# A change to a kernel

A Trainium2 kernel in raw Bass. Each change is traced through the code before it is run; then its result is given, and at the end why.

## The inputs

From the reference program:

~~~python
D_MODEL = 1024
BATCH = 1
SEQ = 512
DEPTH = 1
D_MIX = D_MODEL
DN_WIDTH = D_MIX // 2
DN_HEAD_K = 128
DN_HEAD_V = 128
DN_HEADS = DN_WIDTH // DN_HEAD_V
CONV_WIDTH = 4
CHUNK = 64
DF_WIDTH = D_MIX - DN_WIDTH
DF_HEAD_QK = 64
DF_HEAD_V = 2 * DF_HEAD_QK
DF_HEADS = DF_WIDTH // DF_HEAD_V
Q_BLOCK = 128
EPS = 1e-6
DN_QK = DN_HEADS * DN_HEAD_K
DN_V = DN_HEADS * DN_HEAD_V
DF_QK = DF_HEADS * 2 * DF_HEAD_QK
DF_V = DF_HEADS * DF_HEAD_V
COL_SIZES = (DN_QK, DN_QK, DN_V, DN_V, DN_HEADS, DN_HEADS, DF_QK, DF_QK, DF_V, DF_V)
IN_COLS = sum(COL_SIZES)
COL_OFFSETS = tuple(int(o) for o in np.cumsum(COL_SIZES)[:-1])
N_META = 16
D_FF = 2816
RET_HEADS = 4
RET_DK = 256
RET_DV = 512
RET_CHUNK = 128
ATT_HEADS = 8
ATT_DH = 128
IDX_HEADS = 8
IDX_DH = 64
TOPK_MAX = 256
DSA_QBLOCK = 32
ROPE_THETA = 10000.0
RET_QK = RET_HEADS * RET_DK
RET_V = RET_HEADS * RET_DV
ATT_W = ATT_HEADS * ATT_DH
IDX_Q = IDX_HEADS * IDX_DH
D_IN = sum(IN_SPLITS)
_drawn_inputs = setup_inputs
def setup_inputs(seed=0):
    out = dict(first_inputs(seed))
    for name, value in second_inputs(seed + 1).items():
        if name != "x":
            out[name + "_2"] = value
    return out
def setup_inputs(seed=0):
    import zlib
    import numpy as np
    out = dict(_drawn_inputs(seed))
    spreads = {}
    factors = {'q_gain': 2.765,
     'k_gain': 3.041,
     'lambda_q1': 8.0,
     'lambda_k1': 8.0,
     'lambda_k2': 21.64,
     'df_out_gain': 2.93,
     'ffn1_norm_2': 5.893,
     'mix_norm_2': 4.23,
     'ffn2_norm_2': 7.811,
     'final_norm_2': 8.269,
     'lambda_q2': 3.98}
    for name, (base, spread) in spreads.items():
        noise = np.random.default_rng([zlib.crc32(name.encode()), seed]).standard_normal(out[name].shape)
        drawn = base * np.exp(spread * noise) if base else spread * noise
        out[name] = __import__('jax').numpy.asarray(drawn.astype(out[name].dtype))
    for name, factor in factors.items():
        out[name] = (out[name] * factor).astype(out[name].dtype)
    return out
~~~

## The kernel

This version passes the check below. Parts that the changes do not touch are left out, as marked.

~~~python
from contextlib import ExitStack
import numpy as np
import concourse.bass as bass
from concourse import mybir
F32 = mybir.dt.float32
F32R = mybir.dt.float32r
ALU = mybir.AluOpType
ACT = mybir.ActivationFunctionType
AX = mybir.AxisListType
P = 128
D = 1024
KD = D // P
T = 512
M = 16
TT = M + T
HALF = TT // 2
TQ = slice(M, TT)
NQ = T // P
# ... lines 19 to 25 left out
DF_STEPS = DF_H * NQ
CH = 64
# ... lines 28 to 39 left out
RING = 4
LO_PIECES = 4
# ... lines 42 to 60 left out
        for key in aside_results(point):
# ... lines 62 to 110 left out
        for key, blocks in done_beside(s):
            add(key, blocks)
    for key, blocks in done_beside(IX_STEPS):
# ... lines 114 to 119 left out
        for key, blocks in filled(2 * s):
# ... lines 121 to 123 left out
        for key, blocks in filled(2 * s + 1):
# ... lines 125 to 167 left out
def norms_after(j):
    return (2 * (j - 9), 2 * (j - 9) + 1) if j >= 9 else ()
POINTS = 18
ASIDE_DENSE = [("dqk", 0), ("dqk", 4)] + [("dz", j) for j in range(4)] + [("dv", 1)] + \
    [("dqk", j + c) for j in range(1, 4) for c in (0, 4)] + [("z", j) for j in range(4)]
DF_START = 2 * POINTS
SHARE = [2, 2, 1] + [1, 2] * 5 + [1, 2, 2, 2, 2]
FIRST_POINT = -2
STRETCHES = [(8, -2, -2), (6, -1, -1), (82, 0, 38), (16, 39, 46), (16, 47, 54), (32, 55, 70)]
LAST_POINT = DF_START + 2 * (DF_STEPS - 1) + 8
def aside_units():
    return [(key, u) for key in ASIDE_DENSE for u in range(32 if key[0] == "dv" else 8)]
def dense_points():
    units, points = aside_units(), []
    for count, first, last in STRETCHES:
# ... lines 183 to 188 left out
    assert len(points) == len(units)
# ... lines 190 to 194 left out
def aside_blocks(p):
    ends = [at for at, (key, u) in zip(DENSE_POINTS, ASIDE_UNITS) if u % 8 == 7]
    return sum(at < p for at in ends)
# ... lines 198 to 205 stand in the diff
    p = dense_done(("dqk", i)) + 1
    return p + 1 if (p + 1) % POINTS == POINTS - 1 else p
def norm_at(p, stage):
    return [i for i in range(8) if norm_point(i) + stage == p]
def df_at(p, late):
    s, odd = divmod(p - DF_START, 2)
    s -= late
    return s if 0 <= s < DF_STEPS else None
def aside_results(p):
    keys = [k for key in ASIDE_DENSE if dense_done(key) == p for k in ([("dv", 0), key] if key[0] == "dv" else [key])]
# ... lines 216 to 224 left out
SQUARES_VECTOR = 4
WARMING = 4
ATT_STEPS = ATT_H * NQ
PAIR_STEPS = 2 * NQ
# ... lines 229 to 237 left out
def att_head(s):
    pair, j, _ = att_step(s)
# ... lines 240 to 246 left out
    for key, _ in projection_keys(g):
# ... lines 248 to 257 left out
def done_beside(s):
    units, keys = beside(s), dict(projection_keys(0))
    last = {u[0]: u for u in projection_units(0)}
    return [(u[0], keys[u[0]]) for u in units if u == last[u[0]]]
def fill_places():
    units, complete = {}, {}
    for g in range(ATT_H // 2):
        todo = projection_units(g + 1)
        cost, places, before = sum(u[3] for u in todo), 2 * PAIR_STEPS, 0
        for u in todo:
            at = 2 * PAIR_STEPS * g + before * places // cost
# ... lines 269 to 279 left out
PLACE = {}
FREE = {}
_bank, _count, _main, _delta, _first = {}, {}, 1, 0, 0
for _key, _ in RESULTS:
# ... lines 284 to 287 left out
    elif _key in ASIDE_DENSE:
        _p = {("dv", 1): (2, 2), ("dqk", 4): (0, 1), ("dz", 1): (0, 1), ("dz", 3): (0, 1), ("dqk", 5): (2, 1)}.get(_key, (4, 1))
    elif _key in [("ho", i) for i in LATE_HEADS]:
# ... lines 291 to 293 left out
    elif _key[0] in ("qkv", "ab", "ab_t"):
# ... lines 295 to 301 left out
    elif _key in (("rq", 0, 0), ("rq", 0, 1)):
        _p = (_key[2], 1)
    elif _key[0] in ("aq", "ak", "av", "AS", "AP", "AV"):
# ... lines 305 to 318 left out
    elif _key[0] in ("PT", "PV"):
# ... lines 320 to 328 left out
BLOCK = {}
# ... lines 330 to 332 left out
    BLOCK[_key] = _b
# ... lines 334 to 336 left out
    elif _key[0] in ("dv", "rv"):
        READY[_key] = ("used", _b + 4)
    elif _key[0] in ("hn", "ho"):
# ... lines 340 to 344 left out
BLOCKS = _b
BLOCKS_PADDED = -(-BLOCKS // RING) * RING
CONST = {}
def constants():
# ... lines 349 to 364 left out
    out, at = [], 0
    for name, m in parts.items():
        CONST[name] = (at, at + m.shape[1])
# ... lines 368 to 370 left out
N_CONST = constants().shape[1]
CAUSAL = CONST["causal"][0]
N_KEPT = CONST["causal"][1]
# ... lines 374 to 399 left out
class Own:
    def __init__(self, engine, sem):
        self.engine, self.sem, self.count, self.last = engine, sem, 0, None
    def own(self, ins):
        self.count += 1
        ins.then_inc(self.sem, 1)
        self.last = (self.sem, self.count)
    def sig(self, ins, sem, value):
        ins.then_inc(sem, 1)
        self.last = (sem, value)
    def sync(self):
        self.engine.wait_ge(*self.last)
def build(nc, w_dram, x_dram, meta_dram, const_dram, small_dram, rot_dram, dec_dram, out_dram):
    with ExitStack() as ctx:
        def sb(name, shape, dt=F32, scope=ctx):
            return scope.enter_context(nc.sbuf_tensor(name, shape, dt))
        def sem(name):
            return ctx.enter_context(nc.semaphore(name))
        w_raw = [sb(f"w_raw{i}", [P, 1024]) for i in range(RING)]
# ... lines 419 to 427 stand in the diff
        psum = [ctx.enter_context(nc.psum_tensor(f"slot{i}", [P, 1024], F32)) for i in range(SLOTS)]
        with ExitStack() as scope:
            x_hi = sb("x_hi", [P, KD, TT], F32R, scope)
            x_lo = sb("x_lo", [P, KD, TT], F32R, scope)
        with ExitStack() as scope:
            att_hi = sb("att_hi", [P, ATT_H, T], F32R, scope)
            att_lo = sb("att_lo", [P, ATT_H, T], F32R, scope)
        with ExitStack() as scope:
            relu = [sb(f"relu{i}", [P, 2, T], F32, scope) for i in range(2)]
        with ExitStack() as scope:
            yr = sb("yr", [P, KD, T], F32, scope)
            y_hi = sb("y_hi", [P, 4, T], F32R, scope)
            y_lo = sb("y_lo", [P, 4, T], F32R, scope)
        sb("x_area", [P, 2, KD * TT])
        with ExitStack() as scope:
            fb = lambda name, shape, dt=F32, scope=scope: sb(name, shape, dt, scope)
# ... lines 444 to 449 stand in the diff
                mixed_lo = fb("mixed_lo", [P, KD, T], F32R, after)
            state0 = fb("state", [P, 4, P])
            work = [fb(f"dn_{name}", [P, 4, P]) for name in DN_WORK[:-2]]
            work += [x[:, 0:T].rearrange("p (h c) -> p h c", h=4) for x in xt]
            Sx = [[fb(f"score{i}{c}", [P, T]) for c in range(2)] for i in range(2)]
            Pm = [Sx[i][0] for i in range(2)]
            PTs = fb("prob_t", [P, T])
            sz = qkv[:, 4:12, 0:2 * P].rearrange("p (a j) t -> p a j t", a=2)
            mx = [fb(f"mx{i}", [P, 2]) for i in range(2)]
            sums_ = [fb(f"sum{i}", [P, 2]) for i in range(2)]
            ab = fb("ab", [P, NQ, 8])
            tA = fb("tA", [P, NQ, 4])
            tB = fb("tB", [P, NQ, 4])
            beta = fb("beta", [P, NQ, 4])
            g = fb("g", [P, NQ, 4])
            g_chunk = fb("g_chunk", [P, 2, NQ, 4])
            nea = fb("nea", [P, 4])
            sm = fb("sm", [P, 4, NQ, 4])
# ... lines 468 to 473 stand in the diff
            f_lo = sb("f_lo", [P, KF, TT], F32R, scope)
        with ExitStack() as mix:
            mb = lambda name, shape, dt=F32, scope=mix: sb(name, shape, dt, scope)
            x2_hi = mb("x2_hi", [P, KD, TT], F32R)
            x2_lo = mb("x2_lo", [P, KD, TT], F32R)
            with ExitStack() as scope:
# ... lines 480 to 522 left out
        s_small = sem("small_loaded")
        s_const = sem("const_loaded")
# ... lines 525 to 527 left out
        s_hi = sem("w_hi_made")
        s_half = sem("first_half_block_loaded")
        s_halfhi = sem("first_half_block_hi_made")
        s_warm = sem("warming_tile_set")
        s_lo = sem("w_lo_made")
        s_used = sem("w_block_used")
        s_res = sem("result_ready")
        s_evac = {p: sem(f"evac_bank{p[0]}_{p[1]}") for p in sorted({(a, b) for a, b, _ in PLACE.values()})}
# ... lines 536 to 541 stand in the diff
        s_rsd = sem("rs_used")
        s_xt = sem("xt_made")
        s_uhi = sem("unscaled_x_hi_made")
        s_ulo = sem("unscaled_x_lo_made")
# ... lines 546 to 584 left out
        rv_lo, rvm = y_lo, const[:, CAUSAL:N_KEPT]
        rst_lo = y_hi[:].rearrange("p a c -> p (a c)")
        def ret_scores(buffer, kt):
# ... lines 588 to 593 stand in the diff
            return halves(slot(key)[:])[:, :, 0:HALF]
        def evac_in(key, g):
            s_, v = evac_at(key)
            return s_, v + g
# ... lines 598 to 603 stand in the diff
        def wait_result(eng, key):
            kind, value = READY[key]
            eng.wait_ge({"used": s_used, "summed": s_sqd, "result": s_res}[kind], value)
        def evac_at(key):
            bank, n, count = PLACE[key]
            return s_evac[bank, n], count
        def wait_evac(eng, key):
            eng.wait_ge(*evac_at(key))
        def slot(key):
            bank, n, _ = PLACE[key]
# ... lines 614 to 617 left out
        def heads(ap):
            return ap.rearrange("p (h c) -> p h c", h=4)
# ... lines 620 to 623 left out
        def _(sp):
# ... lines 625 to 631 left out
            sp.dma_start(const[:, CAUSAL:N_KEPT], const_dram[:, CAUSAL:N_KEPT]).then_inc(s_small, 16)
            sp.dma_start(const1[:], const_dram[:, N_KEPT:N_CONST]).then_inc(s_small, 16)
            sp.dma_start(h[:, :, 0:M], meta_dram).then_inc(s_small, 16)
            with sp.Fori(1, BLOCKS_PADDED // RING) as i:
                for j in range(RING):
                    sp.wait_ge(s_lo, i * (RING * LO_PIECES) + LO_PIECES * (j + 1 - RING))
# ... lines 638 to 642 left out
        def _(act):
            A = Own(act, s_a)
            made = {"w": 0, "sq": 0, "rs": 0, "x": 0, "table": None}
            def w_split(upto):
                while made["w"] < min(upto + 1, BLOCKS_PADDED):
# ... lines 648 to 651 left out
                    nc.scalar.activation(w_hi[b % RING][:], w_raw[b % RING][:], ACT.Copy).then_inc(s_hi, 1)
                    made["w"] += 1
            def ahead(key, blocks=1):
# ... lines 655 to 670 stand in the diff
                if made["table"] != LN_EXP:
                    nc.scalar.preload_act_table_set(LN_EXP)
                    made["table"] = LN_EXP
# ... lines 674 to 676 left out
                if w == T:
                    src, dst = slot(key)[:, 0:T], rs0 if key == ("norm", 0) else rs[r % 2][:, 0:T]
                else:
                    src = slot(key)[:].rearrange("p (a c) -> p a c", a=2)[:, :, 0:HALF]
                    dst = rs[r % 2][:].rearrange("p (a c) -> p a c", a=2)
# ... lines 682 to 692 left out
            def copy_out(key, dst, func=ACT.Copy, w=T):
                wait_result(act, key)
                src = slot(key)[:, 0:w] if w != TT else ps_all(key)
                A.sig(nc.scalar.activation(halves(dst) if w == TT else dst, src, func), *evac_at(key))
            def ffn(i, c0):
# ... lines 698 to 701 left out
                act.wait_ge(s_sqd, made["sq"] - KD)
                def w_next(b, g, per):
# ... lines 704 to 706 left out
                    nc.scalar.activation(w_hi[b % RING][:], w_raw[b % RING][:], ACT.Copy).then_inc(s_hi, 1)
                made["table"] = None
                def pair(g, first):
                    for j in range(2):
# ... lines 711 to 714 left out
                        nc.scalar.activation(square[j][:, 0:width], square[j][:, 0:width], ACT.Silu).then_inc(s_fsilu, 1)
                        w_next(b0 + 2 * (first + j) + 1, g, 4)
                        act.wait_ge(s_xt, g * 2 + (m0 + first + j + 1))
                        nc.scalar.activation(f_hi[:, g * 2 + (first + j), c0:TT], xt[j][:, c0:TT], ACT.Copy).then_inc(s_xhi, 1)
# ... lines 719 to 725 left out
                if i == 1:
                    for j in range(KD + 1):
                        if j < KD:
                            w_split(b1 + 3 * j + RING - 1)
                        if j:
                            wait_evac(act, ("down", i, j - 1))
                            nc.scalar.activation(x_hi[:, j - 1, :], h[:, j - 1, :], ACT.Copy, scale=sml("mix_gain", j - 1)).then_inc(s_uhi, 1)
                        if j < KD:
                            w_split(b1 + 3 * j + 2 + RING - 1)
                else:
                    for j in range(KD - 1):
                        w_split(b1 + 3 * j + 3 + RING - 1)
                        act.wait_ge(s_acc, SQUARES_BEFORE_LAST + 2 * j + 1)
                        nc.scalar.activation(h[:, j, TQ], h[:, j, TQ], ACT.Copy, scale=sml("final_gain", j)).then_inc(s_gained, 1)
# ... lines 740 to 748 left out
            act.dma_start(const[:, 0:CAUSAL], const_dram[:, 0:CAUSAL]).then_inc(s_const, 16)
# ... lines 750 to 752 left out
            for k in range(KD):
                if k % 2 == 0:
                    act.wait_ge(s_x[k // 2], 16)
                nc.scalar.activation(mixed_hi[:, k, :], h[:, k, TQ], ACT.Copy, scale=sml("norm_gain", k)).then_inc(s_uhi, 1)
                if k == 0:
                    act.wait_ge(s_half, 16)
                    nc.scalar.activation(w_hi[0][:, 0:512], w_raw[0][:, 0:512], ACT.Copy).then_inc(s_halfhi, 1)
                elif k == 1:
                    act.wait_ge(s_raw[0], 16)
                    nc.scalar.activation(w_hi[0][:, 512:1024], w_raw[0][:, 512:1024], ACT.Copy).then_inc(s_hi, 1)
                    made["w"] = 1
                elif k == KD - 1:
                    w_split(2)
# ... lines 766 to 771 stand in the diff
            srcs = [qkv[:, j, :] for j in range(8)]
            for j in range(8):
                key = ("qkv", j)
                ahead(key)
                wait_evac(act, key)
                A.sig(nc.scalar.activation(qkv[:, j, :], qkv[:, j, :], ACT.Silu), s_silu, j + 1)
                if j >= 3:
                    x_high(1, j - 3, M)
            ahead(("qkv", 8))
            x_high(1, 5, M)
            A.sync()
            squares(srcs[0:2])
            for j in range(9, 13):
                ahead(("qkv", j) if j < 12 else ("ab",))
                for i in norms_after(j):
                    rsqrt(("hn", i), 1.0, T)
                    squares(srcs[i + 2:i + 3])
# ... lines 789 to 794 stand in the diff
            A.sync()
            A.own(nc.scalar.activation(tA[:], tA[:], ACT.Ln, bias=1.0))
            A.sig(nc.scalar.activation(nea[:], sml("a_log", 0, 4), ACT.Exp), s_da, 1)
            made["table"] = None
            for j in range(8, 12):
                A.own(nc.scalar.activation(qkv[:, j, :], qkv[:, j, :], ACT.Silu))
            w_split(BLOCK[ASIDE_DENSE[0]] + RING - 1)
# ... lines 802 to 809 left out
            def aside():
# ... lines 811 to 814 left out
                for key in ASIDE_DENSE:
                    if dense_done(key) == p:
                        name, j = key
                        if name == "dv":
                            for i in range(2):
                                wait_result(act, ("dv", i))
# ... lines 821 to 824 left out
                        src, dst = slot(key)[:, 0:T], (dsz if name == "dz" else dqk)[:, j % 8, :]
                        if name == "z":
                            src, dst = src.rearrange("p (a t) -> p a t", a=2), sz[:, :, j, :]
# ... lines 828 to 881 left out
            for n in range(NQ):
# ... lines 883 to 894 left out
                A.sig(nc.scalar.activation(u[:].rearrange("p h c -> p (h c)"), slot(("u", n))[:, 0:T], ACT.Copy), *evac_at(("u", n)))
                for _ in range(4):
                    aside()
                wait_result(act, ("o", n))
                A.sig(nc.scalar.activation(qkv[:, 0:4, n * P:n * P + P], heads(slot(("o", n))[:, 0:T]), ACT.Copy), *evac_at(("o", n)))
                aside()
# ... lines 901 to 909 stand in the diff
            rsqrt(("ho", 7), 1.0 / P, T)
            made["table"] = None
            for j in range(4):
# ... lines 913 to 928 left out
            def rotate(key, half, w, heads=None):
# ... lines 930 to 933 left out
                else:
                    act.wait_ge(s_sqd, made["sq"] - KD)
# ... lines 936 to 946 left out
            for j in range(4):
# ... lines 948 to 950 left out
                if j == 0:
                    act.wait_ge(s_turned, TURNED[("ik",)])
                    nc.scalar.activation(ik[0:64, :], ik[64:128, :], ACT.Copy).then_inc(s_ik, 1)
            def pack(at):
                for c, part in ((0, x2_hi), (16, x2_hi), (32, x2_lo)):
                    nc.scalar.activation(xm[:, :, c:c + 16], part[:, :, at:at + 16], ACT.Copy).then_inc(s_xm, 1)
# ... lines 957 to 1024 left out
            act.wait_ge(s_used, BLOCK[("av", ATT_H // 2 - 1, 1)] + 2)
# ... lines 1026 to 1035 left out
            for hd in range(RET_H):
# ... lines 1037 to 1039 left out
                for j in range(1 if hd else 2, 4):
# ... lines 1041 to 1044 left out
                    dst = square[j % 2][:, 0:T] if j < 2 else square[j % 2][:]
# ... lines 1046 to 1109 left out
        def _(dve):
            V = Own(dve, s_v)
            made = {"rs": 0, "x": 0, "acc": 0}
            def split(makers, c0=0, k0=0, hi=x_hi, lo=x_lo, ks=None):
                d0 = c0 if hi is x_hi else 0
                ks = ks or range(k0, k0 + len(makers))
                def low(m, k):
                    dve.wait_ge(s_xhi, m + 1)
                    V.sig(nc.vector.tensor_tensor(lo[:, k, d0:], xt[m % 2][:, c0:TT],
                                                  hi[:, k, d0:].bitcast(F32), ALU.subtract), s_xlo, m + 1)
# ... lines 1120 to 1140 left out
                V.sig(nc.vector.tensor_tensor(dst[0:8, 0:T], slot(key)[0:8, 0:T], scale[0:8], ALU.mult), s_few, {"ab": 1, "iw": 2}[name])
# ... lines 1142 to 1147 left out
            for k in range(KD):
# ... lines 1149 to 1151 left out
                nc.vector.scalar_tensor_tensor(mixed_lo[:, k, :], h[:, k, TQ], sml("norm_gain", k), mixed_hi[:, k, :].bitcast(F32),
                                               ALU.mult, ALU.subtract).then_inc(s_ulo, 1)
                if 0 <= k - 3 < SQUARES_VECTOR:
                    V.own(nc.vector.tensor_tensor(squares0[k - 3], h[:, k - 3, TQ], h[:, k - 3, TQ], ALU.mult))
            for k in range(1, KD):
                if k >= SQUARES_VECTOR:
                    dve.wait_ge(s_sq, k + 1 - SQUARES_VECTOR)
# ... lines 1159 to 1218 left out
            dve.wait_ge(s_small, 48)
# ... lines 1220 to 1317 left out
            for n in range(NQ):
# ... lines 1319 to 1381 left out
                for c in range(2):
# ... lines 1383 to 1388 left out
                    last = i == 2 * NQ - 1
# ... lines 1390 to 1404 left out
            def head_out(i):
                def maker(dst, m):
                    src = qkv[:, i, :] if i < 4 else dqk[:, i - 4, :] if i in HO_POINT else dst
# ... lines 1408 to 1416 left out
                    if i < 4:
                        src, dst = (x.rearrange("p (a t) -> p a t", a=2) for x in (src, dst))
# ... lines 1419 to 1449 left out
            def ffn(i, c0):
# ... lines 1451 to 1453 left out
                norm = rs[r % 2][:, 0:TT - c0]
                b0, m0 = BLOCK[("gate", i, 0)], made["x"]
                wide, f0 = c0 == 0, (i - 1) * KF
                def pair(g, first):
                    for j in range(2):
# ... lines 1459 to 1473 left out
                        nc.vector.tensor_tensor(f_lo[:, g * 2 + f, c0:TT], xt[j][:, c0:TT],
                                                f_hi[:, g * 2 + f, c0:TT].bitcast(F32), ALU.subtract).then_inc(s_xlo, 1)
# ... lines 1476 to 1486 left out
                def down(key, j, c, hw):
# ... lines 1488 to 1490 left out
                    src = slot(key)[:, 0:hw]
                    if hw == TT:
                        hh, src = halves(hh), ps_all(key)
# ... lines 1494 to 1506 left out
                for j in range(KD - 1 if i == 2 else KD):
                    down(("down", i, j), j, 0, w)
                    if i == 1:
                        dve.wait_ge(s_uhi, KD + j + 1)
                        nc.vector.scalar_tensor_tensor(x_lo[:, j, :], h[:, j, :], sml("mix_gain", j), x_hi[:, j, :].bitcast(F32),
                                                       ALU.mult, ALU.subtract).then_inc(s_ulo, 1)
# ... lines 1513 to 1517 left out
                def out_part(a, i):
                    k0, k1 = OUT_PARTS[i]
                    part = h[:, k0:k1, M + a * 256:M + a * 256 + 256]
                    norm = rs[0][:, a * 256:a * 256 + 256]
# ... lines 1522 to 1543 left out
            def rotated(key, table, dst, w, rows=slice(0, P)):
# ... lines 1545 to 1547 left out
                src = slot(key)[:, 0:T] if w == T else ps_all(key)
# ... lines 1549 to 1678 left out
            for hd in range(RET_H):
# ... lines 1680 to 1738 left out
                def ret_out(d):
                    def maker(dst, m):
# ... lines 1741 to 1743 left out
                        src = ret_y[:, d, :]
# ... lines 1745 to 1774 left out
        def _(pe):
            done = {"sq": 0, "acc": 0}
            def begin(key):
                for last in FREE[key]:
                    wait_evac(pe, last)
                return slot(key)
            def mm(out, lhsT, rhs, start, stop):
                return nc.tensor.matmul(out, lhsT, rhs, start=start, stop=stop)
            def mm3(out, a, b, start, stop):
# ... lines 1784 to 1811 stand in the diff
                b = BLOCK[key]
                if b:
                    pe.wait_ge(s_lo, LO_PIECES * (b + 1))
                w = (w_hi[b % RING], w_lo[b % RING])
                for i, k in enumerate(order):
                    if made_before is not None:
                        pe.wait_ge(made, made_before + i + 1)
                    if b == 0:
                        pe.wait_ge(s_lo, k * LO_PIECES // KD + 1)
# ... lines 1821 to 1825 left out
            ALL = [(0, 0, HALF), (512, HALF, TT)]
            pe.wait_ge(s_warm, 1)
            for _ in range(WARMING):
                mm(slot(("norm", 0))[:, 0:T], square[0][:, 0:P], square[0][:, 0:T], True, True)
            unscaled = (mixed_hi, mixed_lo)
# ... lines 1831 to 1842 stand in the diff
                for n in range(NQ):
                    m = nc.tensor.transpose(ps[:, n * 8:n * 8 + 8], src[0:8, n * P:n * P + P], const[0:8, 0:8])
# ... lines 1845 to 1857 stand in the diff
                    m = f(ps[:, hd * P:hd * P + P], hd)
                m.then_inc(s_res, 1)
            point = [FIRST_POINT]
            def aside():
                p = point[0]
                point[0] += 1
                for key, u in [unit for at, unit in zip(DENSE_POINTS, ASIDE_UNITS) if at == p]:
                    if u == 0:
                        begin(key)
# ... lines 1867 to 1869 left out
                    if u % 8 == 0:
                        pe.wait_ge(s_lo, LO_PIECES * (b + 1))
                    w = (w_hi[b % RING], w_lo[b % RING])
                    if key[0] == "dv":
                        k, n = divmod(u, 4)
                        tk, ww = slice(M + n * P, M + n * P + P), slice(k % 2 * 512, k % 2 * 512 + 512)
                        m = mm3(slot(("dv", n // 2))[:, n % 2 * 512:n % 2 * 512 + 512], (x_hi[:, k, tk], x_lo[:, k, tk]),
                                (w[0][:, ww], w[1][:, ww]), k == 0, k == KD - 1)
                    else:
                        k = u
                        m = mm3(slot(key)[:, 0:T], (w[0][:, k * P:k * P + P], w[1][:, k * P:k * P + P]),
                                (x_hi[:, k, TQ], x_lo[:, k, TQ]), k == 0, k == KD - 1)
# ... lines 1882 to 1891 stand in the diff
                if s is not None:
                    j, n = s // NQ, s % NQ
                    ps = begin(("S", j, n))
                    for c in range(2):
                        r = slice(64 * c, 64 * c + 64)
                        m = mm(ps[:, c * 512:c * 512 + (n + 1) * P], dqk[r, j, n * P:n * P + P], dqk[r, 4 + j, 0:(n + 1) * P], True, True)
                    m.then_inc(s_res, 1)
                e = df_at(p, 2)
                if e is not None:
# ... lines 1901 to 1905 left out
                    m.then_inc(s_res, 1)
                e = df_at(p, 3)
                if e is not None:
                    j, n, i = e // NQ, e % NQ, e % 2
                    wait_evac(pe, ("PT", j, n))
                    ps = begin(("PV", j, n))
                    for kt in range(n + 1):
                        m = mm(ps[:, 0:P], dv[:, kt, j * P:j * P + P], PTs[:, kt * P:kt * P + P], kt == 0, kt == n)
                    m.then_inc(s_res, 1)
            aside()
            pe.wait_ge(s_dn, 1)
# ... lines 1917 to 1923 stand in the diff
                tok = slice(n * P, n * P + P)
                pe.wait_ge(s_dn, dnv("gB", n))
                four(("gcb", n), lambda o, hd: nc.tensor.transpose(o, gB[:, hd, :], K("ident")))
                four(("N0", n), lambda o, hd: mm(o, qkv[:, 4 + hd, tok], qkv[:, 4 + hd, tok], True, True))
                four(("A0", n), lambda o, hd: mm(o, qkv[:, 4 + hd, tok], qkv[:, hd, tok], True, True))
# ... lines 1929 to 1931 left out
                four(("U0", n), lambda o, hd: nc.tensor.transpose(o, Tm[:, hd, :], K("ident")))
# ... lines 1933 to 1955 left out
                for c in range(2):
# ... lines 1957 to 1964 left out
                    if c:
                        pe.wait_ge(s_dn, dnv("qg", n))
                        ps = begin(("o", n))
                        for hd in range(4):
                            mm(ps[:, hd * P:hd * P + P], vnew[:, hd, :], AT[:, hd, :], hd == 0, False)
                            for e in range(1 if n == 0 else 0, 2):
                                at = hd * P + e * CH
                                m = mm(ps[:, at:at + CH], state[e][:, hd, :], qg[:, hd, e * CH:e * CH + CH], False, (hd, e) == (3, 1))
                        m.then_inc(s_res, 1)
# ... lines 1974 to 1978 left out
            def out_part(j, first, last):
                key, b = ("wo", j), BLOCK[("wo", j)]
                if first == 0:
                    begin(key)
                    pe.wait_ge(s_lo, LO_PIECES * (b + 1))
                w = (w_hi[b % RING], w_lo[b % RING])
                for i in range(first, last):
                    k = HEADS_OUT[i]
                    pe.wait_ge(s_xlo, KD + i + 1)
                    m = mm3(slot(key)[:, 0:T], (w[0][:, k * P:k * P + P], w[1][:, k * P:k * P + P]),
                            (mixed_hi[:, k, :], mixed_lo[:, k, :]), i == 0, i == KD - 1)
# ... lines 1990 to 1996 stand in the diff
                out_part(j, 3, KD)
            for j in range(4, KD):
                out_part(j, 0, KD)
            def ffn(i, parts):
                wide = len(parts) == 2
                b0 = BLOCK[("gate", i, 0)]
                x0 = xlo[0]
                xlo[0] += KD + KF
                def pair(g, first):
                    for j in range(4):
# ... lines 2007 to 2012 left out
                        pe.wait_ge(s_lo, g * (4 * LO_PIECES) + LO_PIECES * (b + 1))
# ... lines 2014 to 2027 left out
                def down(j, g, key, parts, used=True, beside=None):
# ... lines 2029 to 2033 left out
                    for q in range(3):
# ... lines 2035 to 2037 left out
                        pe.wait_ge(s_lo, g * (12 * LO_PIECES) + LO_PIECES * (b + 1))
# ... lines 2039 to 2048 left out
                if i == 1:
                    with pe.Fori(0, 2) as g:
                        for j in range(4):
                            down(j, g, ("down", i, j), parts)
                    return
                for j in range(KD - 1):
                    down(j, 0, ("down", i, j), parts)
                middle = M + T // 2
# ... lines 2057 to 2063 stand in the diff
                    half_sum(0, False)
                    half_sum(1, False)
                    half_sum(0, True)
                down(KD - 1, 0, ("down", i, "first half"), [(0, M, middle)], False).then_inc(s_res, 1)
                down(KD - 1, 0, ("down", i, KD - 1), [(0, middle, TT)], True, beside)
                half_sum(1, True)
            def few_rows(out, k, w):
                low = lambda: mm(out[0:M], xm[:, k, 0:M], w[1], False, False)
# ... lines 2072 to 2075 left out
            def wide(keys):
                sl = [begin(k) for k in keys]
                b = BLOCK[keys[-1]]
                for i in range(4):
                    pe.wait_ge(s_lo, LO_PIECES * (b + i + 1))
# ... lines 2081 to 2100 left out
            def att_out(j, first, last):
                key, b = ("ao", j), BLOCK[("ao", j)]
                if first == 0:
                    begin(key)
                    pe.wait_ge(s_lo, LO_PIECES * (b + 1))
# ... lines 2106 to 2112 left out
            def unit(key, n, k, _):
# ... lines 2114 to 2116 left out
                if key[0] != "av":
# ... lines 2118 to 2120 left out
                    if k == 0:
                        begin(key)
                        pe.wait_ge(s_lo, LO_PIECES * (b + 1))
# ... lines 2124 to 2132 left out
                if n == 0:
                    pe.wait_ge(s_lo, LO_PIECES * (b + 1))
# ... lines 2135 to 2144 left out
                if (n, k) == (NQ - 1, KD - 1):
                    m.then_inc(s_res, 1)
# ... lines 2147 to 2149 left out
            for s in range(IX_STEPS):
# ... lines 2151 to 2156 left out
                m.then_inc(s_res, 1)
# ... lines 2158 to 2163 left out
            for s in range(ATT_STEPS + 2):
                if s < ATT_STEPS:
# ... lines 2166 to 2172 left out
                    m.then_inc(s_res, 1)
                for piece in FILL.get(2 * s, []):
                    unit(*piece)
                if 1 <= s <= ATT_STEPS:
# ... lines 2177 to 2183 left out
                    m.then_inc(s_res, 1)
                for piece in FILL.get(2 * s + 1, []):
                    unit(*piece)
                if s >= 2:
# ... lines 2188 to 2197 left out
                    m.then_inc(s_res, 1)
# ... lines 2199 to 2201 left out
            for hd in range(RET_H):
# ... lines 2203 to 2209 left out
                for kt in range(NQ + 1):
# ... lines 2211 to 2216 left out
                    m.then_inc(s_res, 1)
# ... lines 2218 to 2222 left out
                for d in range(4):
# ... lines 2224 to 2229 left out
                    m.then_inc(s_res, 1)
# ... lines 2231 to 2234 left out
                for j in range(KD):
# ... lines 2236 to 2238 left out
                    pe.wait_ge(s_lo, LO_PIECES * (b + 1))
# ... lines 2240 to 2244 left out
                    m.then_inc(s_used if j % 2 else s_res, 1)
# ... lines 2246 to 2252 left out
        @block.gpsimd
        def _(pool):
            def low(j, p):
# ... lines 2256 to 2268 stand in the diff
                        low(j, p)
def stream(inp):
    z = np.zeros
    w_in, w_out = inp["w_in"][0], inp["w_out"][0]
    blocks = []
    def cols(w):
        k = w.shape[0]
        w = w.reshape(k // P, P, w.shape[1]).transpose(1, 0, 2)
# ... lines 2277 to 2281 left out
    for at in (o[0], o[1], o[2]):
# ... lines 2283 to 2287 left out
    for name, j in ASIDE_DENSE:
        if name == "dv":
            wide(w_in[:, o[8]:o[9]])
        else:
            at = {"dqk": o[6], "dz": o[9], "z": o[3]}[name] + j * P
# ... lines 2293 to 2387 left out
~~~

## The check

Each version is built for the chip and then run in the instruction-level simulator with its race detector on. The run must end, and the outputs must be finite and agree with the reference within bounds. A version can fail by a data race, a semaphore race, a deadlock, NaN or inf, wrong values, a read of memory that it has not written, or a refusal by the build. The simulator fills memory that was never written with NaN and refuses most reads of bytes that still belong to an earlier tile. The race detector takes semaphore waits and drains, with what follows from them, as order. Queue order serves between TensorE's matmuls and transposes, except in the row-tile case below; on another engine it does not order a compute instruction's write after an earlier compute instruction's read, whatever the distance. It also counts as data races, when nothing orders them, two engines on one PSUM bank and 32-partition quadrant, reads included; two matmuls from different row tiles of one tiling mode into one bank and quadrant; and two Pool instructions in which different Q7 cores both read or both write the same 16 partitions, the cores being counted from each operand's start partition. A wait on an engine's compute instruction covers its earlier compute instructions. Most reads of SBUF or PSUM bytes last written under another tensor's name are refused, padding included.

## Change 1, to the kernel above

~~~diff
--- before.py
+++ after.py
@@ -198,8 +198,10 @@
 for _j in range(4):
     assert dense_done(("dqk", 4 + _j)) + 5 < DF_START + 8 * _j
 assert dense_done(("dv", 1)) + 1 < DF_START
-HO_POINT = {**{n: POINTS * (n + 1) + 2 for n in range(NQ - 1)}, **{4 + j: DF_START + 8 * j + 15 for j in range(3)}}
+HO_POINT = {0: POINTS + 2, 1: 61, 2: 64, **{4 + j: DF_START + 8 * j + 15 for j in range(3)}}
 LATE_HEADS = [3, 7]
+HEAD_SUMS = 8
+SPLIT_SUMS = 2 * HEAD_SUMS + 8 - len(LATE_HEADS)
 SILU_POINT = {23 + 2 * j: j for j in range(4)}
 HEADS_OUT = [4, 5, 6, 0, 1, 2, 3, 7]
 def norm_point(i):
@@ -419,9 +421,13 @@
         w_hi = [sb(f"w_hi{i}", [P, 1024], F32R) for i in range(RING)]
         w_lo = [sb(f"w_lo{i}", [P, 1024], F32R) for i in range(RING)]
         h = sb("h", [P, KD, TT])
+        with ExitStack() as scope:
+            const_r = sb("const_r", [P, N_KEPT], F32R, scope)
         const = sb("const", [P, N_KEPT])
         small = sb("small", [P, N_SMALL])
         eps = sb("eps", [P, 1])
+        with ExitStack() as scope:
+            square_r = sb("square_r", [P, 2, TT], F32R, scope)
         square = [sb(f"square{i}", [P, TT]) for i in range(2)]
         rs = [sb(f"rs{i}", [P, TT]) for i in range(2)]
         xt = [sb(f"xt{i}", [P, TT]) for i in range(2)]
@@ -444,6 +450,8 @@
             qkv = fb("qkv", [P, 12, T])
             dsz = fb("dsz", [P, 4, T])
             dqk = fb("dqk", [P, 8, T])
+            with ExitStack() as after:
+                dv_r = fb("dv_r", [P, NQ, T], F32R, after)
             dv = fb("dv", [P, NQ, T])
             with ExitStack() as after:
                 mixed_hi = fb("mixed_hi", [P, KD, T], F32R, after)
@@ -468,6 +476,8 @@
             esm = fb("esm", [P, 4, NQ, 4])
             cb = fb("cb", [P, NQ, 4])
             lamt = fb("lamt", [P, 8])
+            with ExitStack() as after:
+                const1_r = fb("const1_r", [P, N_CONST - N_KEPT], F32R, after)
             const1 = fb("const1", [P, N_CONST - N_KEPT])
         with ExitStack() as scope:
             f_hi = sb("f_hi", [P, KF, TT], F32R, scope)
@@ -536,6 +546,8 @@
         s_eps = sem("eps_set")
         s_sq = sem("square_made")
         s_sqd = sem("square_used")
+        s_sqlo = sem("square_lo_made")
+        s_ones = sem("ones_rounded")
         s_acc = sem("squares_added")
         s_fsilu = sem("ffn_silu_made")
         s_rs = sem("rs_made")
@@ -588,6 +600,11 @@
             at = sum(RET_WIDTHS[:kt])
             return buffer[:, at:at + RET_WIDTHS[kt]]
         rs0, squares0 = dsz[:, 0, :], [dqk[:, k, :] for k in range(KD)]
+        def square_pair(n):
+            if n < HEAD_SUMS:
+                at = 2 * (n % 2)
+                return dv_r[:, at, :], dv[:, at + 1, :], dv_r[:, at + 1, :]
+            return square_r[:, 0, 0:T], square[1][:, 0:T], square_r[:, 1, 0:T]
         def halves(ap):
             return ap.rearrange("p (a c) -> p a c", a=2)
         def ps_all(key):
@@ -598,6 +615,9 @@
         def K(name):
             a, b = CONST[name]
             return const[:, a:b] if b <= N_KEPT else const1[:, a - N_KEPT:b - N_KEPT]
+        def K_rounded(name):
+            a, b = CONST[name]
+            return const_r[:, a:b] if b <= N_KEPT else const1_r[:, a - N_KEPT:b - N_KEPT]
         def sml(name, j=0, w=1):
             a = SMALL[name][0] + j
             return small[:, a:a + w]
@@ -655,16 +675,23 @@
                 w_split(BLOCK[key] + blocks - 1 + RING - 1)
             def squares(srcs):
                 for src in srcs:
-                    q = made["sq"]
-                    if q >= KD + 2:
-                        act.wait_ge(s_sqd, q - KD - 1)
-                    w = src.shape[-1]
-                    nc.scalar.activation(square[q % 2][:, 0:w], src, ACT.Square).then_inc(s_sq, 1)
+                    n = made["sq"] - KD
+                    if n > HEAD_SUMS:
+                        act.wait_ge(s_sqd, n)
+                    elif 2 <= n < HEAD_SUMS:
+                        act.wait_ge(s_sqd, n - 1)
+                    shape = heads if len(src.shape) == 3 else lambda ap: ap
+                    hi, exact, _ = square_pair(n)
+                    A.own(nc.scalar.activation(shape(exact), src, ACT.Square))
+                    nc.scalar.activation(shape(hi), src, ACT.Square).then_inc(s_sq, 1)
                     made["sq"] += 1
             def squares_chunk(n):
-                q = made["sq"]
-                act.wait_ge(s_sqd, q - KD - 1)
-                nc.scalar.activation(heads(square[q % 2][:, 0:T]), qkv[:, 0:4, n * P:n * P + P], ACT.Square).then_inc(s_sq, 1)
+                squares([qkv[:, 0:4, n * P:n * P + P]])
+            def late_square(i, src):
+                n = made["sq"] - KD
+                act.wait_ge(s_sqd, n - LATE_HEADS.index(i))
+                dst = square[LATE_HEADS.index(i)][:, 0:T]
+                nc.scalar.activation(heads(dst) if len(src.shape) == 3 else dst, src, ACT.Square).then_inc(s_sq, 1)
                 made["sq"] += 1
             def rsqrt(key, scale, w):
                 r = made["rs"]
@@ -766,6 +793,8 @@
             for k in range(SQUARES_VECTOR, KD):
                 nc.scalar.activation(squares0[k], h[:, k, TQ], ACT.Square).then_inc(s_sq, 1)
             made["sq"] = KD
+            act.wait_ge(s_const, 16)
+            nc.scalar.activation(K_rounded("ones"), K("ones"), ACT.Copy).then_inc(s_ones, 1)
             act.wait_ge(s_eps, 1)
             rsqrt(("norm", 0), 1.0 / D, T)
             made["table"] = None
@@ -789,6 +818,8 @@
                 if j < 11:
                     x_high(1, j - 3, M)
             w_split(BLOCK[ASIDE_DENSE[0]] + RING - 2)
+            act.wait_ge(s_small, 48)
+            nc.scalar.activation(K_rounded("ones64"), K("ones64"), ACT.Copy).then_inc(s_ones, 1)
             act.wait_ge(s_g, 1)
             A.own(nc.scalar.activation(tA[:], tA[:], ACT.Exp, scale=-1.0))
             A.own(nc.scalar.activation(beta[:], ab[:, :, 0:4], ACT.Exp, scale=-1.0))
@@ -901,9 +932,9 @@
             while point[0] < LAST_POINT:
                 aside()
             A.sync()
-            squares_chunk(3)
+            late_square(3, qkv[:, 0:4, 3 * P:T])
             wait_evac(act, ("PV", DF_H - 1, NQ - 1))
-            squares([dqk[:, 3, :]])
+            late_square(7, dqk[:, 3, :])
             rsqrt(("ho", 3), 1.0 / P, T)
             for i in (4, 5, 6):
                 x_high(1, i, M, mixed_hi)
@@ -1784,28 +1815,29 @@
                 mm(out, a[0], b[0], start, False)
                 mm(out, a[1], b[0], False, False)
                 return mm(out, a[0], b[1], False, stop)
-            def sums(key, n, w, ones="ones"):
+            def sums(key, ones="ones"):
                 ps = begin(key)
-                for i in range(n):
-                    q = done["sq"]
-                    pe.wait_ge(s_sq, KD - SQUARES_VECTOR + q + 1)
-                    if w == T:
-                        m = mm(ps[:, 0:T], K(ones), square[q % 2][:, 0:T], i == 0, i == n - 1)
-                    else:
-                        for a in range(2):
-                            m = mm(ps[:, a * 512:a * 512 + HALF], K(ones), square[q % 2][:, a * HALF:a * HALF + HALF], i == 0, i == n - 1)
-                    m.then_inc(s_sqd, 1)
-                    done["sq"] += 1
+                n = done["sq"]
+                if n < SPLIT_SUMS:
+                    pe.wait_ge(s_sqlo, n + 1)
+                    hi, _, lo = square_pair(n)
+                    mm(ps[:, 0:T], K_rounded(ones), hi, True, False)
+                    m = mm(ps[:, 0:T], K_rounded(ones), lo, False, True)
+                else:
+                    pe.wait_ge(s_sq, KD - SQUARES_VECTOR + n + 1)
+                    m = mm(ps[:, 0:T], K_rounded(ones).bitcast(F32), square[n - SPLIT_SUMS][:, 0:T], True, True)
+                m.then_inc(s_sqd, 1)
+                done["sq"] += 1
                 assert READY[key] == ("summed", done["sq"])
             def total(key, n, w):
                 ps = begin(key)
                 done["acc"] += 2 * n
                 pe.wait_ge(s_acc, done["acc"])
                 if w == T:
-                    m = mm(ps[:, 0:T], K("ones"), square[1][:, 0:T], True, True)
+                    m = mm(ps[:, 0:T], K_rounded("ones").bitcast(F32), square[1][:, 0:T], True, True)
                 else:
                     for a in range(2):
-                        m = mm(ps[:, a * 512:a * 512 + HALF], K("ones"), square[1][:, a * HALF:a * HALF + HALF], True, True)
+                        m = mm(ps[:, a * 512:a * 512 + HALF], K_rounded("ones").bitcast(F32), square[1][:, a * HALF:a * HALF + HALF], True, True)
                 m.then_inc(s_res, 1)
             def dense(key, parts, x=(x_hi, x_lo), made_before=None, order=range(KD), made=s_xlo):
                 ps = begin(key)
@@ -1831,12 +1863,12 @@
             for j in range(12):
                 dense(("qkv", j), [(0, 0, T)], unscaled, made_before=0 if j == 0 else None, made=s_ulo)
                 if j == 1:
-                    pe.wait_ge(s_const, 16)
+                    pe.wait_ge(s_ones, 1)
                     pe.wait_ge(s_acc, 1)
-                    mm(begin(("norm", 0))[:, 0:T], K("ones"), squares0[0], True, True).then_inc(s_res, 1)
+                    mm(begin(("norm", 0))[:, 0:T], K_rounded("ones").bitcast(F32), squares0[0], True, True).then_inc(s_res, 1)
                     done["acc"] = 1
                 for i in norms_after(j):
-                    sums(("hn", i), 1, T)
+                    sums(("hn", i))
             def few_t(name, count, src):
                 pe.wait_ge(s_few, count)
                 ps = begin((name + "_t",))
@@ -1845,13 +1877,13 @@
                 m.then_inc(s_res, 1)
             dense(("ab",), [(0, 0, T)], unscaled)
             for i in norms_after(12):
-                sums(("hn", i), 1, T)
+                sums(("hn", i))
             few_t("ab", 1, xt[0])
             pe.wait_ge(s_xlo, KD)
-            pe.wait_ge(s_small, 48)
+            pe.wait_ge(s_ones, 2)
             pe.wait_ge(s_df, 1)
             ps = begin(("lam",))
-            mm(ps[:, 0:2], K("ones")[0:64], lamt[0:64, 0:2], True, True).then_inc(s_res, 1)
+            mm(ps[:, 0:2], K_rounded("ones").bitcast(F32)[0:64], lamt[0:64, 0:2], True, True).then_inc(s_res, 1)
             def four(key, f):
                 ps = begin(key)
                 for hd in range(4):
@@ -1882,10 +1914,10 @@
                     if u % 8 == 7:
                         m.then_inc(s_used, 1)
                 for i in norm_at(p, 1):
-                    sums(("hn", 8 + i), 1, T, "ones64")
+                    sums(("hn", 8 + i), "ones64")
                 for i, first in HO_POINT.items():
                     if p == first + 1:
-                        sums(("ho", i), 1, T)
+                        sums(("ho", i))
                 if p < DF_START or (p - DF_START) % 2:
                     return
                 s = df_at(p, 0)
@@ -1917,7 +1949,7 @@
             ps = begin(("sm",))
             for i, name in enumerate(("tri", "suffix")):
                 mm(ps[:, 4 * NQ * i:4 * NQ * (i + 1)], K(name), g[:].rearrange("p n h -> p (n h)"), True, True)
-            m = mm(ps[:, 8 * NQ:16 * NQ], K("ones"), g_chunk[:].rearrange("p c n h -> p (c n h)"), True, True)
+            m = mm(ps[:, 8 * NQ:16 * NQ], K_rounded("ones").bitcast(F32), g_chunk[:].rearrange("p c n h -> p (c n h)"), True, True)
             m.then_inc(s_res, 1)
             aside()
             for n in range(NQ):
@@ -1990,7 +2022,7 @@
                 if last == KD:
                     m.then_inc(s_used, 1)
             for i in LATE_HEADS:
-                sums(("ho", i), 1, T)
+                sums(("ho", i))
             for j in range(4):
                 out_part(j, 0, 3)
             for j in range(4):
@@ -2057,7 +2089,7 @@
                 def half_sum(a, last):
                     ps = begin(("norm", 4 + a)) if not last else slot(("norm", 4 + a))
                     pe.wait_ge(s_acc, SQUARES_BEFORE_LAST + 2 * (KD - 1) + (a + 1 if last else 0))
-                    m = mm(ps[:, 0:256], K("ones"), square[0 if last else 1][:, a * 256:a * 256 + 256], not last, last)
+                    m = mm(ps[:, 0:256], K_rounded("ones").bitcast(F32), square[0 if last else 1][:, a * 256:a * 256 + 256], not last, last)
                     if last:
                         m.then_inc(s_res, 1)
                 def beside():
@@ -2256,13 +2288,35 @@
                 piece = slice(p * 1024 // LO_PIECES, (p + 1) * 1024 // LO_PIECES)
                 nc.gpsimd.tensor_tensor(w_lo[j][:, piece], w_raw[j][:, piece], w_hi[j][:, piece].bitcast(F32),
                                         ALU.subtract).then_inc(s_lo, 1)
-            pool.wait_ge(s_halfhi, 1)
-            for j in range(RING):
-                for p in range(LO_PIECES):
-                    if j or p == LO_PIECES // 2:
-                        pool.wait_ge(s_hi, j + 1)
-                    low(j, p)
-            with pool.Fori(1, BLOCKS_PADDED // RING) as i:
+            made = {"w": 0, "sq": 0}
+            def lows(upto):
+                while made["w"] <= upto:
+                    b = made["w"]
+                    for p in range(LO_PIECES):
+                        if (b, p) == (0, 0):
+                            pool.wait_ge(s_halfhi, 1)
+                        elif p == (0 if b else LO_PIECES // 2):
+                            pool.wait_ge(s_hi, b + 1)
+                        low(b % RING, p)
+                    made["w"] += 1
+            def square_lows(count):
+                for _ in range(count):
+                    n = made["sq"]
+                    hi, exact, lo = square_pair(n)
+                    pool.wait_ge(s_sq, KD - SQUARES_VECTOR + n + 1)
+                    nc.gpsimd.tensor_tensor(lo, exact, hi.bitcast(F32), ALU.subtract).then_inc(s_sqlo, 1)
+                    made["sq"] += 1
+            lows(BLOCK[("qkv", 8)] + RING - 1)
+            square_lows(2)
+            for j in range(9, 13):
+                lows(BLOCK[("qkv", j) if j < 12 else ("ab",)] + RING - 1)
+                square_lows(sum(i + 2 < HEAD_SUMS for i in norms_after(j)))
+            for p in range(FIRST_POINT, LAST_POINT):
+                lows(BLOCK[ASIDE_DENSE[0]] + aside_blocks(p + 1) + RING - 1)
+                square_lows(len(norm_at(p, -1)) + sum(p == first - 1 for first in HO_POINT.values()))
+            assert made["sq"] == SPLIT_SUMS
+            lows(-(-made["w"] // RING) * RING - 1)
+            with pool.Fori(made["w"] // RING, BLOCKS_PADDED // RING) as i:
                 for j in range(RING):
                     pool.wait_ge(s_hi, i * RING + (j + 1))
                     for p in range(LO_PIECES):
~~~

### Trace

1. The diff, hunk by hunk.
- `HO_POINT` moves heads 1 and 2 to 61 and 64; adds `HEAD_SUMS = 8`, `SPLIT_SUMS = 22`.
- Adds the aliases `const_r`, `square_r`, `dv_r`, `const1_r` (F32R) over `const`, `square0/1`, `dv`, `const1`.
- Adds semaphores `s_sqlo`, `s_ones`, and helpers `square_pair`, `K_rounded`.
- ACT: `squares` writes an exact and a rounded square; adds `late_square` and two in-place roundings of ones.
- PE: `sums` becomes two F32R matmuls for n below `SPLIT_SUMS`, and one F32 matmul for the late heads; printed `K("ones")` reads become `K_rounded("ones")`, bitcast to F32 beside F32 operands.
- Pool: the unrolled part covers the aside phase and makes low parts of squares.

2. Aliases. `square_r` is 2*528*4 = 4224 bytes; each `square` is 2112, a multiple of 32. So `square_r[:, 1, 0:T]` lies exactly on `square[1][:, 0:T]`. Each other alias has the shape of the tensor after it and its scope closes first, so SBUF does not grow.

3. Rounded ones. Who writes them before the first read? ACT does `act.wait_ge(s_const, 16)`, then writes `K_rounded("ones")` and increments `s_ones`. PE does `pe.wait_ge(s_ones, 1)` before the norm 0 matmul. That also carries the DMA wait, so `few_t` reading `const[0:8, 0:8]` keeps its order. `ones64` follows `s_small` 48, and PE waits `s_ones` 2 before `lam`, ahead of every "ones64" sum. The DMA of `const[:, 0:CAUSAL]` was issued by ACT earlier, so ACT does not wait for something still behind it. All printed PE reads of ones now use the `_r` name. An unprinted `K("ones")` would be refused; none is shown. Value 1 is unaffected by rounding.

4. Head squares, n = 0..7, in `dv`. n = 0: hi in `dv_r[:, 0]`, exact in `dv[:, 1]`, lo over exact. n = 1 uses rows 2 and 3. n = 2 reuses rows 0 and 1 after `s_sqd >= 1`, set by sum 0. n = 7 waits 6, i.e. sum 5. PE waited `s_sqlo` before each sum, so that wait also covers the Pool's read and write. Correct. Does the real `dv` overwrite them early? ACT copies `dv` only after `wait_result(act, ("dv", i))`, whose PE matmuls come after sum 7. Closed.

5. Names and operands. ACT writes exact as `dv`/`square1` and hi as the `_r` name; the Pool waits `s_sq` on the second ACT instruction, which covers the first, and reads each under its writing name. It writes lo as `_r`, and PE reads `_r`. Pool operands are all SBUF with one partition start, so each core stays on its partitions. F32 minus bitcast F32 into F32R is the same form as `low`. Both matmul operands are F32R, N = 512, one bank, start then stop. hi plus lo retains almost all of the fp32 square.

6. Squares n = 8..21 share one pair. n = 8 has no wait: does PE still read the warming tile? ACT's earlier `rsqrt(("norm", 0), ...)` waits for a result issued after the warming matmuls. n = 9 waits `s_sqd >= 9`, i.e. sum 8; n = 21 waits 21. No overwrite.

7. Late squares. n = 22: wait 22 - 0, `square[0]`. n = 23: wait 23 - 1 = 22, `square[1]`. PE reads `square[n - 22]` after `s_sq >= 4 + n + 1`. Sum 21 finished before both writes. The count 8 + 8 + 6 = 22 matches `assert made["sq"] == SPLIT_SUMS`.

8. `A.own` in `squares` moves `A.last` forward. A later `A.sync()` then waits on a later ACT instruction, which covers the earlier ones. `s_a` has one counter, so no increment is ambiguous.

9. Pool order in the projection phase. ACT: `ahead(("qkv", 8))`, two squares, then for j = 9..12 `ahead`, and squares of `srcs[i + 2:i + 3]`. Pool: `lows(BLOCK[("qkv", 8)] + RING - 1)`, `square_lows(2)`, then lows for j and as many squares as `i + 2 < 8`: 2, 2, 2, 0. Total 8. The last low before the first squares needs only block qkv 7 used, and PE's first sum comes after qkv 9, whose low is already made. No cycle.

10. Pool in the asides. At p it makes lows up to `aside_blocks(p + 1) + RING - 1`, needing only blocks finished by point p. PE sums run at `norm_point + 1` and `first + 1`, two points after the squares. PE does its dense units before sums. Pool therefore never needs a later sum to release a block. After the loop `made["w"]` is rounded up to a multiple of 4 and the `Fori` starts at that quotient; the `s_hi` values continue.

11. Does the single pair stall ACT against PE? Using an even spread of `STRETCHES`, squares fall near -2, 0, 19, 34, 38, 42, 46, 50, 54, 58, 60, 63, 66. The old head points 38 and 56 would have put squares at 37 and 55, beside 38 and 54; 61 and 64 leave gaps of at least 2. But dqk 3 ends near 50 and `HO_POINT[4]` is 51, so two squares can both land at 50.

12. That double. The second square waits for PE's sum at 52. Blocks: at 50 the lows reach about three blocks past the current one, so dqk 7 at 51 and 52 has its weights. ACT's main stream has four asides between the copies of `u` and `o`; with n = 2 these are points 49 to 52, so PE needs no main ACT work there. PE's PT at 50 belongs to step 5, whose S was issued at 46; sums at 52 precede the S of 52. The Pool has already made the first lo before it waits for the second. A cycle would need DVE's work at 50 or 51 to need ACT's softmax step after the squares. Those lines are left out; the two-step lag in `df_at(p, 2)` suggests slack. No cycle appears in printed lines, but this is the residual risk.

13. Moved heads. Chunk 1 and chunk 2 outputs are copied into `qkv` before points 35 and 53, ahead of squares at 60 and 63. The points 20, 51, 59, 61, 64, 67 are distinct, so PE's dict iteration cannot misorder heads, and `assert READY[key]` checks the count. Results end before `LAST_POINT` 74.

14. Weighing. Names, reuse waits and counts close. The riskiest new access is the reuse of `square_r`/`square[1]`, closed by `act.wait_ge(s_sqd, n)` after PE's `s_sqlo` wait. The only open failure is a deadlock around point 50, not shown by the printed lines. Forecast: the version passes.

Verdict before the run: it passes the check (chance of passing: 77 in 100).

### Result

The version passed the check. It also gave the right result on a Trainium2 chip.

## Why change 1 passed

A near version read memory that it had not written, or went out of bounds:

~~~text
RuntimeError: Attempt to read data for sbuf tensor const (id: 20) accessed memory that's potentially conflicting with
  - const_r (line 417, 
~~~

From that version to this one:

~~~diff
--- before.py
+++ after.py
@@ -1826,5 +1826,5 @@
                 else:
                     pe.wait_ge(s_sq, KD - SQUARES_VECTOR + n + 1)
-                    m = mm(ps[:, 0:T], K(ones), square[n - SPLIT_SUMS][:, 0:T], True, True)
+                    m = mm(ps[:, 0:T], K_rounded(ones).bitcast(F32), square[n - SPLIT_SUMS][:, 0:T], True, True)
                 m.then_inc(s_sqd, 1)
                 done["sq"] += 1
@@ -1835,8 +1835,8 @@
                 pe.wait_ge(s_acc, done["acc"])
                 if w == T:
-                    m = mm(ps[:, 0:T], K("ones"), square[1][:, 0:T], True, True)
+                    m = mm(ps[:, 0:T], K_rounded("ones").bitcast(F32), square[1][:, 0:T], True, True)
                 else:
                     for a in range(2):
-                        m = mm(ps[:, a * 512:a * 512 + HALF], K("ones"), square[1][:, a * HALF:a * HALF + HALF], True, True)
+                        m = mm(ps[:, a * 512:a * 512 + HALF], K_rounded("ones").bitcast(F32), square[1][:, a * HALF:a * HALF + HALF], True, True)
                 m.then_inc(s_res, 1)
             def dense(key, parts, x=(x_hi, x_lo), made_before=None, order=range(KD), made=s_xlo):
@@ -1866,5 +1866,5 @@
                     pe.wait_ge(s_ones, 1)
                     pe.wait_ge(s_acc, 1)
-                    mm(begin(("norm", 0))[:, 0:T], K("ones"), squares0[0], True, True).then_inc(s_res, 1)
+                    mm(begin(("norm", 0))[:, 0:T], K_rounded("ones").bitcast(F32), squares0[0], True, True).then_inc(s_res, 1)
                     done["acc"] = 1
                 for i in norms_after(j):
@@ -1884,5 +1884,5 @@
             pe.wait_ge(s_df, 1)
             ps = begin(("lam",))
-            mm(ps[:, 0:2], K("ones")[0:64], lamt[0:64, 0:2], True, True).then_inc(s_res, 1)
+            mm(ps[:, 0:2], K_rounded("ones").bitcast(F32)[0:64], lamt[0:64, 0:2], True, True).then_inc(s_res, 1)
             def four(key, f):
                 ps = begin(key)
@@ -1950,5 +1950,5 @@
             for i, name in enumerate(("tri", "suffix")):
                 mm(ps[:, 4 * NQ * i:4 * NQ * (i + 1)], K(name), g[:].rearrange("p n h -> p (n h)"), True, True)
-            m = mm(ps[:, 8 * NQ:16 * NQ], K("ones"), g_chunk[:].rearrange("p c n h -> p (c n h)"), True, True)
+            m = mm(ps[:, 8 * NQ:16 * NQ], K_rounded("ones").bitcast(F32), g_chunk[:].rearrange("p c n h -> p (c n h)"), True, True)
             m.then_inc(s_res, 1)
             aside()
@@ -2090,5 +2090,5 @@
                     ps = begin(("norm", 4 + a)) if not last else slot(("norm", 4 + a))
                     pe.wait_ge(s_acc, SQUARES_BEFORE_LAST + 2 * (KD - 1) + (a + 1 if last else 0))
-                    m = mm(ps[:, 0:256], K("ones"), square[0 if last else 1][:, a * 256:a * 256 + 256], not last, last)
+                    m = mm(ps[:, 0:256], K_rounded("ones").bitcast(F32), square[0 if last else 1][:, a * 256:a * 256 + 256], not last, last)
                     if last:
                         m.then_inc(s_res, 1)
~~~

The change rounds the ones matrix in place. ACT reads `K("ones")` under the name `const` and writes the same bytes as `K_rounded("ones")`, named `const_r`. From then on the check's rule on bytes last written under another tensor's name refuses a `const` read of those columns as an operand of a matmul such as these. Every printed later read of the ones therefore goes through `const_r`: plain beside the F32R square halves, and `.bitcast(F32)` beside F32 operands such as `squares0[0]`, `lamt`, `g_chunk` and `square[1]`.

The near version differs only in six hunks, where these matmuls kept `K(ones)` or `K("ones")`. Its message says that a read of `const` conflicts with `const_r`. It names no instruction; the norm 0 matmul is likely the first, since it is the first ones matmul on the PE after `pe.wait_ge(s_ones, 1)`, with only the `s_acc` wait between.

The bytes are also ordered: ACT waits `s_const` 16 before rounding, and PE waits `s_ones` 1 before its first use. "ones64" follows `s_small` 48 and `s_ones` 2. The value one should survive rounding unchanged.

The shared square buffers hold as well. For n from 9 to 21, `act.wait_ge(s_sqd, n)` keeps square n out until sums 0 to n - 1 are done, and each of those sums waited for `s_sqlo`, hence for the Pool's read and write.

The trace in hindsight. The forecast was right. Step 3 decided it, by following the ones bytes from their writer to each printed reader; it also said that a leftover `K("ones")` "would be refused", which the near version bears out. Steps 4, 6 and 7 close the reuse of the squares. Step 11 assumed an even spread for the left-out placement code, and step 12 guessed slack in left-out DVE lines. The pass settles that no deadlock arises around point 50, but not the assumed point numbers. The chip result was reported separately as right.

To carry over. When a change rewrites a constant in place under an alias of another dtype, follow every later read of those bytes and check that it uses the alias name, bitcast where the other operand is F32, and waits for the rewrite.
